# A change to a kernel

A Trainium2 kernel in Tile. Each change is traced through the code before it is run; then its result is given, and at the end why.

## The inputs

From the reference program:

~~~python
D_MODEL = 1024
BATCH = 1
SEQ = 512
DEPTH = 1
DEC_BATCH = 1
DEC_SEQ = 1024
PAST_LEN = 128
EPS = 1e-6
CHUNK = 64
CONV_K = 5
D_FF = 4 * D_MODEL
GLA_HEADS = 4
GLA_DK = D_MODEL // 16
GLA_DV = D_MODEL // 8
GLA_RANK = 16
GLA_NORMALIZER = 16.0
GDN_HEADS = 4
GDN_DH = D_MODEL // 8
SSD_DINNER = D_MODEL
SSD_HEADDIM = 64
SSD_HEADS = SSD_DINNER // SSD_HEADDIM
SSD_GROUPS = 2
SSD_HPG = SSD_HEADS // SSD_GROUPS
SSD_DSTATE = 64
GLA_QK = GLA_HEADS * GLA_DK
GLA_V = GLA_HEADS * GLA_DV
GDN_W = GDN_HEADS * GDN_DH
SSD_CONV_CH = SSD_DINNER + 2 * SSD_GROUPS * SSD_DSTATE
D_MIX = GLA_V + GDN_W + SSD_DINNER
IN_SPLITS = (GLA_QK, GLA_QK, GLA_V, GLA_V, 2 * GLA_RANK,
             3 * GDN_W, GDN_W, 2 * GDN_HEADS, 2 * GDN_HEADS,
             SSD_DINNER, SSD_CONV_CH, 2 * SSD_HEADS)
D_IN_PROJ = 2 * GLA_QK + 2 * GLA_V + 2 * GLA_RANK + 4 * GDN_W + 4 * GDN_HEADS + SSD_DINNER + SSD_CONV_CH + 2 * SSD_HEADS
kernel_name = "hymba_style_bidir_gla_gdn_ssd_encoder"
~~~

The reference program's inputs, by name, type and shape:

~~~text
x_prompt: float32 [1, 512, 1024]
x_sample: float32 [1, 1024, 1024]
norm_mix_w: float32 [1, 1024]
w_in: float32 [1, 1024, 5968]
gla_gk_up: float32 [1, 2, 16, 256]
gla_gk_bias: float32 [1, 2, 256]
gla_norm_w: float32 [1, 128]
gdn_conv_w: float32 [1, 5, 1536]
gdn_A_log: float32 [1, 2, 4]
gdn_dt_bias: float32 [1, 2, 4]
gdn_norm_w: float32 [1, 128]
ssd_conv_w: float32 [1, 5, 1280]
ssd_conv_b: float32 [1, 1280]
ssd_A_log: float32 [1, 2, 16]
ssd_dt_bias: float32 [1, 2, 16]
ssd_D: float32 [1, 16]
ssd_norm_w: float32 [1, 1024]
w_out: float32 [1, 2048, 1024]
norm_mlp_w: float32 [1, 1024]
w_up: float32 [1, 1024, 4096]
w_down: float32 [1, 4096, 1024]
norm_f_w: float32 [1024]
~~~

## The kernel

This version passes the check below. Parts that the changes do not touch are left out, as marked.

~~~python
import math
import heapq
from contextlib import ExitStack, contextmanager
import concourse.bass as bass
import concourse.tile as tile
from concourse import mybir
from concourse._compat import with_exitstack
F32 = mybir.dt.float32
F32R = mybir.dt.float32r
AF = mybir.ActivationFunctionType
ALU = mybir.AluOpType
PSUM = bass.MemoryType.PSUM
DRAM = bass.MemoryType.DRAM
P = 128
D = 1024
KT = 8
EPS = 1e-6
NEG = -1.0e30
LEAD = 47
WHOLE, HALVES = (slice(0, 512),), (slice(0, 256), slice(256, 512))
XN = 5
G_SMALL = 0
G_GDN = 1
G_SB, G_SC = 17, 18
G_SSD = 19
G_GLA = 35
NG = 47
C_NMIX, C_NMLP, C_NF = 0, 8, 16
C_GTAP = 24
C_STAP = 84
C_SBIAS = 134
C_GLAN, C_GDNN = 144, 145
C_SSDN, C_SSDD = 146, 154
C_GBIAS, C_ALOG, C_SGN, C_MDT, C_KEEP = 162, 163, 164, 165, 166
C_UPB = 167
NPK = 171
class Buf:
    def __init__(self, name, shape, dtype, ring=None, real=None, track=True):
        self.name, self.shape, self.dtype, self.ring, self.real, self.track = name, tuple(shape), dtype, ring, real, track
        self.acc = []
        self.slot = self.last = None
        self.left = 0
class V:
    def __init__(self, buf, off, ap, box, dmap, dtype):
        self.buf, self.off, self.ap, self.box, self.dmap, self.dtype = buf, off, tuple(ap), tuple(box), dmap, dtype
    @staticmethod
    def of(buf):
        ap, st = [], 1
        for n in reversed(buf.shape):
            ap.append((st, n))
            st *= n
        nd = len(buf.shape)
        return V(buf, 0, reversed(ap), [(0, n) for n in buf.shape], tuple(range(nd)), buf.dtype)
    @property
    def shape(self):
        return tuple(n for _, n in self.ap)
    def __getitem__(self, idx):
# ... lines 58 to 60 left out
        for i, (st, n) in enumerate(self.ap):
            x = idx[i] if i < len(idx) else slice(None)
            d = self.dmap[i]
            if isinstance(x, int):
# ... lines 65 to 82 left out
    def rearrange(self, pat, **sz):
        lhs, rhs = (self._parse(x) for x in pat.split("->"))
        one = {}
        assert len(lhs) == len(self.ap)
        for g, (st, n), d in zip(lhs, self.ap, self.dmap):
            known = math.prod(sz[k] for k in g if k in sz)
            for k in g:
                if k not in sz:
                    sz[k] = n // known
            cur = st * n if st else 0
            for k in g:
                cur = cur // sz[k] if st else 0
                one[k] = (cur, sz[k], d if len(g) == 1 else None)
        ap, dm = [], []
        for g in rhs:
            st, n, d = one[g[-1]]
            for k in reversed(g[:-1]):
                s2, n2, _ = one[k]
                assert n2 == 1 or s2 == st * n or n == 1, pat
                if n == 1:
                    st = s2
                n *= n2
            ap.append((st, n))
            dm.append(d if len(g) == 1 else None)
        return V(self.buf, self.off, ap, self.box, tuple(dm), self.dtype)
# ... lines 108 to 121 left out
    def to_broadcast(self, shape):
        ap = [(0, m) if n == 1 and m != 1 else (st, n) for (st, n), m in zip(self.ap, shape)]
        assert tuple(n for _, n in ap) == tuple(shape)
        return V(self.buf, self.off, ap, self.box, (None,) * len(ap), self.dtype)
    def bitcast(self, dt):
        return V(self.buf, self.off, self.ap, self.box, self.dmap, dt)
    def free(self):
        return math.prod(n for _, n in self.ap[1:])
    def real(self):
        r = bass.AP(tensor=self.buf.real.tensor, offset=self.off, ap=[list(x) for x in self.ap])
        return r if self.dtype == self.buf.dtype else r.bitcast(self.dtype)
# ... lines 133 to 136 left out
    def __init__(self, name, width, n, side, space=None, more=0, after=None, look=0):
        self.name, self.width, self.n, self.side, self.space, self.more, self.after, self.look = (
            name, width, n, side, space, more, after, look)
        self.base = n
        self.order = []
        self.next = 0
        self.slots = None
        self.blocked = []
TABLES = {AF.Tanh: ("exp_and_others",), AF.Exp: ("exp_and_others", "natural_log_exp_and_others"),
          AF.Ln: ("natural_log",), "Ln+Exp": ("natural_log_exp_and_others", "natural_log")}
class Rec:
    def __init__(self):
        self.ops, self.lane, self.rings, self.uid, self.shift = [], "dense", {}, 0, 0
    def ring(self, name, width, n, side="left", **kw):
        self.rings[name] = Ring(name, width, n, side, **kw)
    def tile(self, ring, shape, dtype=F32, name="t"):
        self.uid += 1
        r = self.rings[ring]
        assert math.prod(shape[1:]) <= r.width, (name, shape)
        b = Buf(f"{name}_{self.uid}", shape, dtype, r)
        r.order.append(b)
        return V.of(b)
    def engine(self, name):
        return Eng(self, name)
class Eng:
    def __init__(self, rec, name):
        self._rec, self._name = rec, name
# ... lines 164 to 202 left out
    def _covers(v):
        return math.prod(n for _, n in v.ap) == math.prod(h - l for l, h in v.box)
# ... lines 205 to 231 left out
def ports(o):
    vs = [x for x in list(o.args) + list(o.kw.values()) if isinstance(x, V)]
    ins = [v for v in vs[1:] if v.free() > 1 and not (v.buf.ring is not None and v.buf.ring.space is not None)]
    return len(ins) > (0 if o.eng == "gpsimd" else 1)
LAT = {
# ... lines 237 to 242 left out
SLOT = {"tensor": 200.0, "scalar": 160.0, "vector": 140.0, "gpsimd": 85.0, "sync": 950.0}
DMAISS, DMAGO, DMABW = 475.0, 650.0, 360.0
SLACK = 100.0
TABLE = 1283.0
PATIENCE = 6000.0
GAIN = 1000.0
PORTS = 0.45
URGENT, LOADS = 70, 400
SMALL, SHARE = 600.0, 1.5
AHEAD = dict(dense=500, sample=500, mix=100000)
def schedule(rec):
# ... lines 254 to 289 left out
    table = [None]
    small = [0.0]
    order = []
    def switch(o):
        return o.act is not None and table[0] not in o.act
# ... lines 295 to 324 left out
    def push(e, i):
        heapq.heappush(hot[e][ops[i].lane == "mix"], (ops[i].key, i))
    def pop(e):
        dense, mix = hot[e]
        if dense and mix:
            o = ops[dense[0][1]]
            f = fronts[o.lane]
            if e == "tensor":
                first = dense if small[0] > SMALL else mix
            else:
                first = mix if f and o.pos > f[-1].pos + (LOADS if e == "sync" else URGENT) else dense
        else:
            first = dense or mix
        return heapq.heappop(first)[1]
    def enable(o):
        f = fronts[o.lane]
        if o.eng != "tensor" and f and o.pos > f[-1].pos + AHEAD[o.lane] and any(
                b.ring is not None and b.slot is None for b in o.bufs.values()):
            heapq.heappush(early[o.lane], (o.pos, o.idx))
            return
        t = slots(o)
        if t is not None:
            for e in o.flex or (o.eng,):
                if e not in o.queued:
                    o.queued.add(e)
                    heapq.heappush(cold[e], (max(t, o.ready), o.idx))
    def unblock(r):
        w, r.blocked = [o for o in r.blocked if not o.done], []
        for o in w:
            if any(b.ring is r and b.slot is None and b.pos > r.next + r.look + 2 for b in o.bufs.values()):
                r.blocked.append(o)
            else:
                o.stuck = False
                enable(o)
# ... lines 359 to 363 left out
    while n < len(ops):
# ... lines 365 to 444 left out
        if e == "tensor":
            small[0] = max(0.0, small[0] + (SHARE * c if c < 150.0 else -c))
        order.append(o)
        o.done = True
# ... lines 449 to 480 left out
def replay(tc, rec, order, pools):
    nc = tc.nc
    def conv(x):
        return x.real() if isinstance(x, V) else x
    with tc.manual_schedule():
        for o in order:
            for b in o.new:
                b.real = pools(b).tile(list(b.shape), b.dtype, tag=f"{b.ring.name}{b.slot}", name=b.name, bufs=1)
            if o.load:
                nc.scalar.preload_act_table_set(o.load)
            getattr(getattr(nc, o.eng), o.meth)(*[conv(x) for x in o.args], **{k: conv(x) for k, x in o.kw.items()})
@with_exitstack
def kernel_body(ctx, tc, xp_t, xs_t, w_in, w_out, w_up, w_down, par, up, out_p, out_s):
    rec = Rec()
    PE, DVE, ACT, POOL, SP, ANY = (
        rec.engine(x) for x in ("tensor", "vector", "scalar", "gpsimd", "sync", "either"))
    cp = ctx.enter_context(tc.tile_pool(name="cp", bufs=1))
    dp = ctx.enter_context(tc.tile_pool(name="dp", bufs=1, space=DRAM))
# ... lines 499 to 508 left out
    def const(shape, name):
        return V.of(Buf(name, shape, F32, real=cp.tile(list(shape), F32, name=name)))
    def dram(shape, name):
        return V.of(Buf(name, shape, F32, real=dp.tile(list(shape), F32, name=name)))
    def ext(ap):
        return V.of(Buf(ap.tensor.name, ap.shape, F32, real=ap, track=False))
    xp_t, xs_t, w_in, w_out, w_up, w_down, par, up, out_p, out_s = (
        ext(x) for x in (xp_t, xs_t, w_in, w_out, w_up, w_down, par, up, out_p, out_s))
    page = lambda shape, name: rec.tile("p", shape, F32, name)
    small = lambda shape, name: rec.tile("s", shape, F32, name)
    psm = lambda shape, name: rec.tile("m", shape, F32, name)
    psd = lambda name: rec.tile("d", [P, 512], F32, name)
    tmp = lambda name: rec.tile("e", [P, 512], F32, name)
    @contextmanager
    def lane(x):
        old, rec.lane = rec.lane, x
        yield
        rec.lane = old
    @contextmanager
    def shifted(n):
        rec.shift += n
        yield
        rec.shift -= n
    def mm(o, l, r, start=True, stop=True, **kw):
        PE.matmul(o, l, r, start=start, stop=stop, **kw)
    def act(o, i, f, **kw):
        ACT.activation(o, i, f, **kw)
    def copy(o, i, **kw):
        ACT.activation(o, i, AF.Copy, **kw)
    def tt(e, o, a, b, op):
        e.tensor_tensor(o, a, b, op=op)
    MUL, ADD, SUB = ALU.mult, ALU.add, ALU.subtract
    def stt(o, a, sc, b, op0, op1):
        DVE.scalar_tensor_tensor(o, a, sc, b, op0=op0, op1=op1)
    def bc(ap, shape):
        return ap.to_broadcast(shape)
    ident = const([P, P], "ident")
    POOL.memset(ident, 0.0)
    POOL.affine_select(ident, ident, pattern=[[-1, P]], compare_op=ALU.not_equal, fill=1.0, base=0,
                       channel_multiplier=1)
    ones = const([P, P], "ones")
    DVE.memset(ones, 1.0)
    onesr = V.of(Buf("onesr", (P, P), F32R, real=cp.tile([P, P], F32R, name="onesr")))
    copy(onesr, ones)
    pk = const([P, NPK], "pk")
    SP.dma_start(pk, par)
# ... lines 555 to 573 left out
    def mkseq(name, x, out, n):
        s = Seq()
        s.name, s.x, s.out, s.n = name, x, out, n
        s.C, s.nb = n // P, n // 512
        s.raw = [dram([P, n], f"raw_{name}_{g}") for g in range(NG)]
        s.mix = [dram([P, n], f"mix_{name}_{g}") for g in range(16)]
# ... lines 580 to 582 left out
        s.shr = [dram([P, s.C, 2, P], f"shr_{name}_{h}") for h in range(4)]
        s.pkd = [[dram([P, s.C, 4, P], f"pkd_{name}_{h}_{d}") for d in range(2)] for h in range(4)]
        s.nd = [[dram([P, s.C, P], f"nd_{name}_{h}_{d}") for d in range(2)] for h in range(4)]
        s.zt = [dram([2, s.C, 4, 32, 32], f"zt_{name}_{h}") for h in range(4)]
        s.xt = [dram([2, s.C, 4, 32, 32], f"xt_{name}_{h}") for h in range(4)]
        s.et = const([P, 4, 2, s.C], f"et_{name}")
        s.colt = const([P, s.C, 4, 24], f"col_{name}")
# ... lines 590 to 592 left out
    def piece(src):
        w = rec.tile("w", [P, 2, 512], F32R, "w")
        split(src, w, ANY)
        return w
    def wtile(src, nk=KT):
        st = rec.tile("wst", [P, nk * P], F32, "wst")
        SP.dma_start(st, src)
        return [piece(st[:, k:k + 512]) for k in range(0, nk * P, 512)]
    def split(src, hl, e):
        copy(hl[:, 0, :], src)
        tt(e, hl[:, 1, :], src, hl[:, 0, :].bitcast(F32), SUB)
    def colsum(ps, src, *parts):
        copy(parts[0], src)
        tt(ANY, parts[1], src, parts[0].bitcast(F32), SUB)
        for i in range(2):
            mm(ps, onesr, parts[i], i == 0, i == 1)
    def colsum_page(ps, src):
        colsum(ps, src, *(rec.tile("p", [P, 512], F32R, "cs") for _ in range(2)))
    def unit(ps, w, hs, nk=KT):
        n = 0
        for k in range(nk):
            a, b = (w[k // 4][:, i, k % 4 * P:(k % 4 + 1) * P] for i in range(2))
            hh, hl = hs[k][:, 0, :], hs[k][:, 1, :]
            for l, r in ((a, hh), (a, hl), (b, hh)):
                mm(ps, l, r, n == 0, n == 3 * nk - 1)
                n += 1
    def rsq(ps, dst, scale, b=None, room=None):
        act(dst, ps, AF.Ln, bias=eps, scale=scale, tables="Ln+Exp")
        act(dst, dst, AF.Exp, scale=-0.5, bias=(b if b is not None else 0.0))
        if room is not None:
            stt(room, dst, -0.5 * scale, dst, MUL, MUL)
            stt(room, ps, EPS / scale, room, ADD, MUL)
            stt(dst, room, 1.5, dst, ADD, MUL)
    def rms(src, sums=((DVE, (0, 1, 2, 3, 4, 5, 6)), (DVE, (7,))), n=512):
# ... lines 627 to 636 left out
        ps = psd("nps")[:, 0:n]
        mm(ps, ones, acc[0], True, False)
        mm(ps, ones, acc[1], False, True)
        rsq(ps, acc[0], 1.0 / D, room=acc[1])
        return acc[0]
    def norm_split(src, wcol, r=None):
        out = []
        for k in range(KT):
            h = tmp("nh")
            if r is None:
                DVE.tensor_scalar(h, src(k), col(wcol + k), None, op0=MUL)
            else:
                stt(h, src(k), col(wcol + k), r, MUL, MUL)
            hl = rec.tile("q4", [P, 2, 512], F32R, "h")
            split(h, hl, ANY)
            out.append(hl)
        return out
    def load(s, b, between=None):
        xt = []
        for k2 in range(4):
            x = rec.tile("q4", [P, 2, 512], F32, "xt")
            SP.dma_start(x, s.x[2 * k2:2 * k2 + 2, :, b * 512:(b + 1) * 512].rearrange("k p t -> p k t"))
            xt.append(x)
            if k2 == 0 and between:
                between()
        return lambda k: xt[k // 2][:, k % 2, :]
    def in_proj(p, s):
        n, rp, rs = [0], [], []
        def half():
            n[0] += 1
            return rec.tile("x" if n[0] <= XN else "q4", [P, 2, 512], F32R, "h")
        def features_prompt():
            x, h = [], []
            for k2 in range(4):
                x.append(rec.tile("q4", [P, 2, 512], F32, "xt"))
                SP.dma_start(x[k2], p.x[2 * k2:2 * k2 + 2].rearrange("k p t -> p k t"))
                for k in (2 * k2, 2 * k2 + 1):
                    hl, v = half(), x[k2][:, k % 2, :]
                    copy(hl[:, 0, :], v, scale=col(C_NMIX + k))
                    stt(hl[:, 1, :], v, col(C_NMIX + k), hl[:, 0, :].bitcast(F32), MUL, SUB)
                    h.append(hl)
            return x, h
        def sample_rms(b):
# ... lines 680 to 687 left out
            colsum(ps, acc, *(rec.tile("e", [P, 512], F32R, "cs") for _ in range(2)))
# ... lines 689 to 691 left out
        def features_sample(b):
            h = []
            r = sample_rms(b)
            for k in range(KT):
                v = tmp("xs")
                SP.dma_start(v, s.x[k, :, b * 512:(b + 1) * 512])
                stt(v, v, col(C_NMIX + k), r, MUL, MUL)
                hl = half()
                split(v, hl, ANY)
                h.append(hl)
            return h
        def out(q, g, b, w, h):
            ps = psd("ip")
            unit(ps, w, h)
            v = tmp("ev")
            if q is p:
                tt(DVE, v, ps, rp[0], MUL)
            else:
                copy(v, ps)
            SP.dma_start(q.raw[g][:, b * 512:(b + 1) * 512], v)
        w = wtile(w_in[0])
        x, hp = features_prompt()
        hs = []
        for g in range(LEAD):
# ... lines 716 to 720 left out
            if g == 0:
                rs.append(rec.tile("q4", [P, 2, 512], F32, "rb"))
# ... lines 723 to 729 left out
    def gates(s, b):
        sl = slice(b * 512, (b + 1) * 512)
        p = page([P, 512], "gp")
        SP.dma_start(p, s.raw[G_SMALL][:, sl])
        bs = slice(4 * b, 4 * b + 4)
        keep = page([64, 4, P], "keep")
        POOL.memset(keep, 1.0)
# ... lines 737 to 745 left out
        DVE.tensor_scalar(u, e, 1.0, None, op0=ADD)
# ... lines 747 to 752 left out
        tt(DVE, l, l, u, SUB)
        stt(l, y, 0.0, l, ALU.max, ADD)
        g = e
        DVE.tensor_scalar(g, l, coef[0:64, :], None, op0=MUL)
        DVE.tensor_scalar(l, l, 1.0e-18, None, op0=ALU.max)
        act(l, l, AF.Ln, tables="Ln+Exp")
        DVE.tensor_scalar(l, l, pk[0:64, C_MDT:C_MDT + 1], None, op0=MUL)
        cum = page([64, 4, P], "cum")
        fl = lambda t: t.rearrange("p c t -> p (c t)")
        kf, cf = fl(keep), fl(cum)
        DVE.tensor_tensor_scan(cf[0:32, :], kf[0:32, :], g[0:32, :], 0.0, op0=MUL, op1=ADD)
        DVE.tensor_tensor_scan(cf[32:64, ::-1], kf[32:64, ::-1], g[32:64, ::-1], 0.0, op0=MUL, op1=ADD)
        SP.dma_start(s.cumd[:, sl], cf)
        qa = page([P, 4, P], "qa")
        l3 = l.rearrange("p (c t) -> p c t", t=P)
        tt(DVE, qa[0:64], l3, cum, SUB)
        tt(DVE, l3[0:32], qa[0:32], bc(cum[0:32, :, P - 1:P], [32, 4, P]), ADD)
        tt(DVE, l3[32:64], qa[32:64], bc(cum[32:64, :, 0:1], [32, 4, P]), ADD)
        DVE.tensor_scalar(l, l, 80.0, None, op0=ALU.min)
        act(qa[64:128], l3, AF.Exp)
        pt = psm([P, 4, P], "pt")
        for c in range(4):
            PE.transpose(pt[:, c, :], qa[:, c, :], ident)
        copy(s.colt[:, bs], pt.rearrange("p c (g x) -> p c g x", x=32)[:, :, :, 0:24])
        for d in range(2):
            act(s.ecol[:, bs, d, :], s.colt[:, bs, d, 16:24], AF.Exp, scale=-1.0)
        DVE.tensor_scalar(s.neg[:, bs], s.ecol[:, bs, :, 0:4], -1.0, None, op0=MUL)
        ut = page([P, 512], "upt")
        for j in range(2):
            SP.dma_start(ut[64 + 32 * j:96 + 32 * j, :], up)
        for h in range(4):
            if h % 2 == 0:
                pus = [psm([P, 512], "up") for _ in range(2)]
                for j in range(2):
                    r = slice(64 + 32 * j, 96 + 32 * j)
                    mm(pus[j], ut[r, (h + j) * P:(h + j + 1) * P], p[r, :])
            pu = pus[h % 2]
            a = page([P, 512], "la")
            act(a, pu, AF.Abs, bias=col(C_UPB + h))
            act(a, a, AF.Exp, scale=-1.0)
            act(a, a, AF.Ln, bias=1.0, tables="Ln+Exp")
            v = page([P, 512], "lv")
            DVE.tensor_scalar(v, pu, col(C_UPB + h), 0.0, op0=ADD, op1=ALU.min)
            tt(DVE, v, v, a, SUB)
            SP.dma_start(s.lsd[h][:, sl], v)
    def conv(s, g, b, tap, bias):
        x = page([P, 516], "cx")
        lo, hi = 512 * b - 2, 512 * b + 514
        a, z = max(lo, 0), min(hi, s.n)
        if a > lo:
            POOL.memset(x[:, 0:a - lo], 0.0)
        if z < hi:
            POOL.memset(x[:, z - lo:516], 0.0)
        SP.dma_start(x[:, a - lo:z - lo], s.raw[g][:, a:z])
        y = page([P, 512], "cy")
        act(y, x[:, 0:512], AF.Identity, scale=tap(0), bias=(bias if bias is not None else zero))
        for i in range(1, 5):
            stt(y, x[:, i:i + 512], tap(i), y, MUL, ADD)
        t = x[:, 0:512]
        act(t, y, AF.Tanh)
        stt(y, t, 1.0, y, ADD, MUL)
        return y
    def rows(dst, s, r, b):
        src = s.cumd[r:r + 1, b * 512:(b + 1) * 512]
        SP.dma_start(dst, bc(src.rearrange("(o r) t -> o r t", o=1), [dst.shape[0], 1, 512]).rearrange("p r t -> p (r t)"))
    def mask(ap, d, fill):
        sg = 1 if d == 0 else -1
        POOL.affine_select(ap, ap, pattern=[[0, 4], [sg, P]], compare_op=ALU.is_ge, fill=fill, base=0,
                           channel_multiplier=-sg)
    def transp(f):
        pt = psm([P, 4, P], "tp")
        for c in range(4):
            PE.transpose(pt[:, c, :], f[:, c * P:(c + 1) * P], ident)
        return pt
    def to_tok(f, name="tok"):
        pt = transp(f)
        t = page([P, 4, P], name)
        copy(t, pt)
        return t
    def silu2(z):
        t = page([P, 512], "sz")
        act(t, z, AF.Tanh, scale=0.5)
        stt(z, t, 1.0, z, ADD, MUL)
    def head_out(s, b, o, gg, wcol, kt):
        sl = slice(b * 512, (b + 1) * 512)
        sq = page([P, 512], "hs")
        act(sq, o, AF.Square)
        ps = psm([P, 512], "hps")
        colsum_page(ps, sq)
        rsq(ps, sq, 1.0 / P)
        tt(DVE, sq, o, sq, MUL)
        gt = page([P, 512], "hg")
        SP.dma_start(gt, s.raw[gg][:, sl])
        silu2(gt)
        stt(gt, sq, wcol, gt, MUL, MUL)
        SP.dma_start(s.mix[kt][:, sl], gt)
    def states(s, dec, nh, dS):
        C = s.C
        m = P * C
        POOL.memset(dec[0:64, :, C - 1:C], 0.0)
        POOL.memset(dec[64:128, :, 0:1], 0.0)
        w = P // nh
        d0 = rec.tile("q", [P, nh, w, C], F32, "d0")
        copy(d0, bc(dec.rearrange("p h (o c) -> p h o c", o=1), [P, nh, w, C]))
        POOL.memset(dS[0:64, :, C - 1:C], 0.0)
        POOL.memset(dS[64:128, :, 0:1], 0.0)
        Sx = rec.tile("q", [P, P, C], F32, "Sx")
        POOL.memset(Sx[0:64, 0, 0:1], 0.0)
        POOL.memset(Sx[64:128, P - 1, C - 1:C], 0.0)
        f0 = d0.rearrange("p h x c -> p (h x c)")
        f1, fx = dS.rearrange("p x c -> p (x c)"), Sx.rearrange("p x c -> p (x c)")
        DVE.tensor_tensor_scan(fx[0:64, 1:m], f0[0:64, 0:m - 1], f1[0:64, 0:m - 1], 0.0, op0=MUL, op1=ADD)
        DVE.tensor_tensor_scan(fx[64:128, m - 2::-1], f0[64:128, m - 1:0:-1], f1[64:128, m - 1:0:-1], 0.0,
                               op0=MUL, op1=ADD)
        return Sx
    def gdn_pre(s, h, b):
        g0 = G_GDN + 4 * h
        sl = slice(b * 512, (b + 1) * 512)
        bs = slice(4 * b, 4 * b + 4)
        vf = conv(s, g0 + 2, b, lambda i: gtap(8 + h, i), None)
        vt = to_tok(vf)
        SP.dma_start(s.shr[h][:, bs, 1, :], vt)
        kf = conv(s, g0 + 1, b, lambda i: gtap(4 + h, i), None)
        qf = conv(s, g0, b, lambda i: gtap(h, i), None)
        for f, b_ in ((kf, None), (qf, lnq)):
            sq = page([P, 512], "l2")
            act(sq, f, AF.Square)
            ps = psm([P, 512], "l2p")
            colsum_page(ps, sq)
            rsq(ps, sq, 1.0, b_)
            tt(DVE, f, f, sq, MUL)
        SP.dma_start(s.shr[h][:, bs, 0, :], kf.rearrange("p (c t) -> p c t", t=P))
        kt = transp(kf)
        for d in range(2):
            kd = page([P, 4, P], "kd")
            wc = 64 + d * 32 + 16 + h
            tt(DVE, kd, kt, bc(s.colt[:, bs, wc // 32, wc % 32:wc % 32 + 1], [P, 4, P]), MUL)
            SP.dma_start(s.pkd[h][d][:, bs, 3, :], kd)
        L, N, A = [], [], []
        for d in range(2):
            R = page([P, 4, P], "R")
            rows(R.rearrange("p c t -> p (c t)"), s, d * 32 + 16 + h, b)
            e = page([P, 4, P], "eR")
            act(e, R, AF.Exp)
            POOL.tensor_copy(s.et[:, h, d, bs], e[:, :, (P - 1) * (1 - d)])
            tt(POOL, e, qf.rearrange("p (c t) -> p c t", t=P), e, MUL)
            SP.dma_start(s.pkd[h][d][:, bs, 2, :], e)
            mask(R, d, NEG)
            for c in range(4):
                cx = d * 32 + 16 + h
                act(R[:, c, :], R[:, c, :], AF.Exp, bias=s.colt[:, 4 * b + c, cx // 32, cx % 32:cx % 32 + 1])
            L.append(R)
            N.append(page([P, 4, P], "N"))
            A.append(page([P, 4, P], "A"))
        for c2 in range(2):
            ps = psm([P, 2, 2, P], "kk")
            for c in range(2):
                t0 = (2 * c2 + c) * P
                mm(ps[:, c, 0, :], kf[:, t0:t0 + P], kf[:, t0:t0 + P])
                mm(ps[:, c, 1, :], kf[:, t0:t0 + P], qf[:, t0:t0 + P])
            ls = slice(2 * c2, 2 * c2 + 2)
            for d in range(2):
                for c in range(2):
                    cl = 2 * c2 + c
                    stt(N[d][:, cl, :], ps[:, c, 0, :], s.ecol[:, 4 * b + cl, d, 4 + h:5 + h], L[d][:, cl, :], MUL, MUL)
                tt(DVE, A[d][:, ls, :], ps[:, :, 1, :], L[d][:, ls, :], MUL)
        for d in range(2):
            SP.dma_start(s.nd[h][d][:, bs, :], N[d])
            SP.dma_start(s.pkd[h][d][:, bs, 0, :], A[d])
            Dg = small([P, 4, 32], "Dg")
            for q in range(4):
                qs = slice(32 * q, 32 * q + 32)
                copy(Dg[qs], N[d][qs, :, qs])
            if d == 1:
                Dt = small([P, 4, 32], "Dt")
                DVE.transpose(Dt.rearrange("p c x -> p (c x)"), Dg.rearrange("p c x -> p (c x)"))
                Dg = Dt
            SP.dma_start(s.zt[h][d, bs].rearrange("c q r x -> (q r) c x"), Dg)
    def gdn_inv(s, hs):
        ni = 8 * s.C
        m = ni * len(hs)
        Z = rec.tile("q", [m, 32, 32], F32, "Z")
        X = rec.tile("q", [m, 32, 32], F32, "X")
        T = page([m, 256], "T")
        for i, h in enumerate(hs):
            SP.dma_start(Z[i * ni:(i + 1) * ni], s.zt[h].rearrange("d c q r x -> (d c q) r x"))
        POOL.memset(X, 0.0)
        POOL.memset(X.rearrange("p r x -> p (r x)")[:, ::33], 1.0)
        for r in range(31, 0, -1):
            w = 32 - r
            t3 = T[:, :r * w].rearrange("p (a b) -> p a b", b=w)
            tt(DVE, t3, bc(Z[:, 0:r, r:r + 1], [m, r, w]), bc(X[:, r:r + 1, r:], [m, r, w]), MUL)
            tt(DVE, X[:, 0:r, r:], X[:, 0:r, r:], t3, SUB)
        for i, h in enumerate(hs):
            SP.dma_start(s.xt[h].rearrange("d c q r x -> (d c q) r x"), X[i * ni:(i + 1) * ni])
    def gdn_merge(s, h, d, b):
        bs = slice(4 * b, 4 * b + 4)
        N = page([P, 4, P], "Nm")
        SP.dma_start(N, s.nd[h][d][:, bs])
        I0 = small([P, 4, 32], "I0")
        SP.dma_start(I0, s.xt[h][d, bs].rearrange("c q r x -> (q r) c x"))
        I1 = small([P, 4, 32], "I1")
        DVE.transpose(I1.rearrange("p c x -> p (c x)"), I0.rearrange("p c x -> p (c x)"))
        Yb, Yt = (I0, I1) if d == 0 else (I1, I0)
        t = page([P, 4, P], "TT")
        POOL.memset(t, 0.0)
        q32 = lambda q: slice(32 * q, 32 * q + 32)
        for q in range(4):
            copy(t[q32(q), :, q32(q)], Yb[q32(q)])
        pairs = ((0, 1), (2, 3)) if d == 0 else ((1, 0), (3, 2))
        ha, hb = (0, 1) if d == 0 else (1, 0)
        p12 = psm([P, 4, 4, 32], "q12")
        p1, p2 = p12[:, 0], p12[:, 1]
        for c in range(4):
            for x, y in pairs:
                mm(p1[q32(y), c, :], N[q32(x), c, q32(y)], Yt[q32(x), c, :], tile_position=(32 * x, 32 * y))
        q1 = small([P, 4, 32], "q1")
        for x, y in pairs:
            copy(q1[q32(y)], p1[q32(y)])
        p2 = psm([P, 4, 32], "q2")
        for c in range(4):
            for x, y in pairs:
                mm(p2[q32(x), c, :], q1[q32(y), c, :], Yb[q32(y), c, :], tile_position=(32 * y, 32 * x))
                mm(p2[q32(y), c, :], Yb[q32(y), c, :], q1[q32(y), c, :], tile_position=(32 * y, 32 * y))
        yt = page([P, 4, 64], "yt")
        x, y = pairs[ha]
        xa, xb = slice(32 * (x % 2), 32 * (x % 2) + 32), slice(32 * (y % 2), 32 * (y % 2) + 32)
        POOL.memset(yt[q32(x), :, xb], 0.0)
        copy(yt[q32(x), :, xa], Yt[q32(x)])
        copy(yt[q32(y), :, xb], Yt[q32(y)])
        DVE.tensor_scalar(yt[q32(y), :, xa], p2[q32(y)], -1.0, None, op0=MUL)
        for x, y in pairs:
            DVE.tensor_scalar(t[q32(x), :, q32(y)], p2[q32(x)], -1.0, None, op0=MUL)
        sa, sb = slice(64 * ha, 64 * ha + 64), slice(64 * hb, 64 * hb + 64)
        p3 = psm([P, 4, 64], "q3")
        for c in range(4):
            mm(p3[sb, c, :], N[sa, c, sb], yt[sa, c, :])
        q3 = page([P, 4, 64], "q3")
        copy(q3[sb], p3[sb])
        p4 = psm([P, 4, 64], "q4")
        for c in range(4):
            mm(p4[sa, c, :], q3[sb, c, :], t[sb, c, sb])
        DVE.tensor_scalar(t[sa, :, sb], p4[sa], -1.0, None, op0=MUL)
        SP.dma_start(s.pkd[h][d][:, bs, 1, :], t)
    def gdn_chain(s, hs):
        C = s.C
        o = {(h, b): page([P, 4, P], "o") for h in hs for b in range(s.nb)}
        S = {}
        for st in range(C):
            last = st == C - 1
            W = []
            for h in hs:
                for d in range(2):
                    c = st if d == 0 else C - 1 - st
                    pk_ = page([P, 4, P], "pk")
                    SP.dma_start(pk_, s.pkd[h][d][:, c])
                    sh = page([P, 2, P], "sh")
                    SP.dma_start(sh, s.shr[h][:, c])
                    W.append((h, d, c, [pk_[:, i, :] for i in range(4)], sh[:, 0, :], sh[:, 1, :]))
            rr, U = {}, {}
            for h, d, c, pk_, kf, vtok in W:
                rr[h, d] = vtok
                if st:
                    p1 = psm([P, P], "ks")
                    mm(p1, kf, S[h, d])
                    rr[h, d] = small([P, P], "r")
                    stt(rr[h, d], p1, s.neg[:, c, d, h:h + 1], vtok, MUL, ADD)
            for h, d, c, (A, TT, QD, kd), kf, vtok in W:
                p2 = psm([P, P], "tr")
                mm(p2, TT, rr[h, d])
                U[h, d] = small([P, P], "U")
                copy(U[h, d], p2, scale=s.ecol[:, c, d, 4 + h:5 + h])
            for h, d, c, (A, TT, QD, kd), kf, vtok in W:
                Sd = S.get((h, d))
                p3 = psm([P, P], "o")
                if st:
                    mm(p3, Sd, QD, True, False)
                if not last:
                    p4 = psm([P, P], "ds")
                    mm(p4, kd, U[h, d])
                    Sn = small([P, P], "S")
                    if st:
                        stt(Sn, Sd, s.et[:, h, d, c:c + 1], p4, MUL, ADD)
                    else:
                        DVE.tensor_copy(Sn, p4)
                    S[h, d] = Sn
                mm(p3, U[h, d], A, st == 0, True)
                oc = o[h, c // 4][:, c % 4, :]
                if st < C // 2:
                    copy(oc, p3)
                else:
                    tt(DVE, oc, oc, p3, ADD)
        for h in hs:
            for b in range(s.nb):
                head_out(s, b, o[h, b].rearrange("p c t -> p (c t)"), G_GDN + 4 * h + 3, hn[:, 1:2], 4 + h)
    def gdn_heads(s, hs):
        for h in hs:
            for b in range(s.nb):
                gdn_pre(s, h, b)
    def gdn_solve(s, hs):
        gdn_inv(s, hs)
        for h in hs:
            for d in range(2):
                for b in range(s.nb):
                    gdn_merge(s, h, d, b)
    def ssd(s):
        blk = range(s.nb)
        Bf = [conv(s, G_SB, b, lambda i: stap(8, i), sbias(8)) for b in blk]
        Cf = [conv(s, G_SC, b, lambda i: stap(9, i), sbias(9)) for b in blk]
        Btok = [to_tok(Bf[b]) for b in blk]
        pc = []
        for b in blk:
            pc.append([psm([P, 4, P], "cbp") for _ in range(2)])
            for c in range(4):
                cs = slice(c * P, (c + 1) * P)
                for g in range(2):
                    gs = slice(64 * g, 64 * g + 64)
                    mm(pc[b][g][:, c, :], Bf[b][gs, cs], Cf[b][gs, cs])
            for g in range(2):
                cbt = page([P, 4, P], "cb")
                copy(cbt, pc[b][g])
                pc[b][g] = cbt
        for g in range(2):
            gs = slice(64 * g, 64 * g + 64)
            Cd, cb, acc = [], [], []
            for b in blk:
                cd = page([P, 512], "Cd")
                for hf in range(2):
                    copy(cd[64 * hf:64 * hf + 64, :], Cf[b][gs, :])
                Cd.append(cd)
                cb.append(pc[b][g])
                acc.append(page([P, 512], "acc"))
            for t in range(4 * g, 4 * g + 4):
                ssd_tile(s, g, t, Btok, Cd, cb, acc)
            for b in blk:
                ps = psm([P, 512], "gps")
                colsum_page(ps, acc[b])
                rsq(ps, acc[b], 1.0 / 2048)
                SP.dma_start(s.rbs[g][:, b * 512:(b + 1) * 512], acc[b])
    def ssd_tile(s, g, t, Btok, Cd, cb, acc):
        C = s.C
        blk = range(s.nb)
        xf = [conv(s, G_SSD + 2 * t, b, lambda i: stap(t, i), sbias(t)) for b in blk]
        xtok = [to_tok(xf[b]) for b in blk]
        dS = rec.tile("q", [P, 2, 64, C], F32, "dS")
        dec = small([P, 2, C], "dec")
        Cx = {}
        for b in blk:
            ps = psm([P, 2, 2, 2, 64], "ds")
            Xw = [page([P, 2, 2, 2, 64], "Xw") for _ in range(2)]
            for hh in range(2):
                x = page([P, 4, P], "Cx")
                for d in range(2):
                    rows(x[64 * d:64 * d + 64].rearrange("p c t -> p (c t)"), s, d * 32 + 2 * t + hh, b)
                act(x, x, AF.Exp)
                POOL.tensor_copy(dec[0:64, hh, 4 * b:4 * b + 4], x[0:64, :, P - 1])
                POOL.tensor_copy(dec[64:128, hh, 4 * b:4 * b + 4], x[64:128, :, 0])
                tt(DVE, x, x, Cd[b].rearrange("p (c t) -> p c t", t=P), MUL)
                Cx[b, hh] = x
            for c2 in range(2):
                for d in range(2):
                    w0 = 64 + d * 32 + 2 * t
                    cs = slice(4 * b + 2 * c2, 4 * b + 2 * c2 + 2)
                    w = s.colt[:, cs, w0 // 32, w0 % 32:w0 % 32 + 2].rearrange("p c (h o) -> p c h o", o=1)
                    tt(POOL if d else DVE, Xw[c2][:, :, :, d, :],
                       xtok[b][:, 2 * c2:2 * c2 + 2].rearrange("p c (h x) -> p c h x", x=64), bc(w, [P, 2, 2, 64]), MUL)
                for j in range(2):
                    mm(ps[64 * j:64 * j + 64, c2].rearrange("p h d x -> p (h d x)"), Btok[b][:, 2 * c2 + j, 64 * g:64 * g + 64],
                       Xw[c2][:, j].rearrange("p h d x -> p (h d x)"))
            for j in range(2):
                for d in range(2):
                    copy(dS[64 * d:64 * d + 64, :, :, 4 * b + j:4 * b + 4:2].rearrange("p h x c -> p c h x"),
                         ps[64 * j:64 * j + 64, :, :, d, :])
        Sx = states(s, dec, 2, dS.rearrange("p h x c -> p (h x) c"))
        for b in blk:
            sl = slice(b * 512, (b + 1) * 512)
            ps = psm([P, 4, P], "y")
            eb = []
            for hh in range(2):
                E = []
                for d in range(2):
                    R = page([P, 4, P], "E")
                    cx = d * 32 + 2 * t + hh
                    rows(R.rearrange("p c t -> p (c t)"), s, cx, b)
                    mask(R, d, NEG)
                    for c in range(4):
                        act(R[:, c, :], R[:, c, :], AF.Exp, bias=s.colt[:, 4 * b + c, cx // 32, cx % 32:cx % 32 + 1])
                    E.append(R)
                tt(DVE, E[0], E[0], E[1], ADD)
                tt(DVE, E[0], E[0], cb[b], MUL)
                eb.append(E[0])
            for c in range(4):
                for first in (True, False):
                    for hh in range(2):
                        hs = slice(64 * hh, 64 * hh + 64)
                        if first:
                            mm(ps[hs, c, :], Sx[:, hs, 4 * b + c], Cx[b, hh][:, c, :], True, False)
                        else:
                            mm(ps[hs, c, :], xtok[b][:, c, hs], eb[hh][:, c, :], False, True)
            z = page([P, 512], "z")
            SP.dma_start(z, s.raw[G_SSD + 2 * t + 1][:, sl])
            y = page([P, 512], "y")
            stt(y, xf[b], col(C_SSDD + t), ps.rearrange("p c t -> p (c t)"), MUL, ADD)
            silu2(z)
            tt(DVE, z, z, y, MUL)
            SP.dma_start(s.mix[8 + t][:, sl], z)
            if t % 4 == 0:
                act(acc[b], z, AF.Square)
            else:
                act(y, z, AF.Square)
                tt(DVE, acc[b], acc[b], y, ADD)
    def gla_head(s, h):
        C = s.C
        blk = range(s.nb)
        g0 = G_GLA + 6 * (h // 2)
        hr = 64 * (h % 2)
        mid, tot, ko = (small([P, C], x) for x in ("mid", "tot", "ko"))
        qd, kd, vtok = [], [], []
        dS = rec.tile("q", [P, P, C], F32, "dS")
        keepg = page([P, 4, P], "keepg")
        POOL.memset(keepg, 1.0)
        POOL.memset(keepg[0:64, :, 0:1], 0.0)
        POOL.memset(keepg[64:128, :, P - 1:P], 0.0)
        for b in blk:
            sl = slice(b * 512, (b + 1) * 512)
            bs = slice(4 * b, 4 * b + 4)
            vf = page([P, 512], "vf")
            SP.dma_start(vf, s.raw[g0 + 2 + 2 * (h % 2)][:, sl])
            vtok.append(to_tok(vf))
            q, k, g, G = (page([P, 4, P], x) for x in ("q", "k", "g", "G"))
            fl = lambda t: t.rearrange("p c t -> p (c t)")
            SP.dma_start(fl(g), s.lsd[h][:, sl])
            for hf in range(2):
                hs = slice(64 * hf, 64 * hf + 64)
                SP.dma_start(fl(q)[hs], s.raw[g0][hr:hr + 64, sl])
                SP.dma_start(fl(k)[hs], s.raw[g0 + 1][hr:hr + 64, sl])
            kf, gf, Gf = fl(keepg), fl(g), fl(G)
            DVE.tensor_tensor_scan(Gf[0:64, :], kf[0:64, :], gf[0:64, :], 0.0, op0=MUL, op1=ADD)
            DVE.tensor_tensor_scan(Gf[64:128, ::-1], kf[64:128, ::-1], gf[64:128, ::-1], 0.0, op0=MUL, op1=ADD)
            POOL.tensor_copy(mid[0:64, bs], G[0:64, :, 63])
            POOL.tensor_copy(mid[64:128, bs], G[64:128, :, 64])
            POOL.tensor_copy(tot[0:64, bs], G[0:64, :, P - 1])
            POOL.tensor_copy(tot[64:128, bs], G[64:128, :, 0])
            tt(DVE, G, G, bc(mid[:, bs].rearrange("p (c o) -> p c o", o=1), [P, 4, P]), SUB)
            tt(DVE, ko[:, bs], tot[:, bs], mid[:, bs], SUB)
            sc = 1.0 / 16.0
            for x in (ko, mid, tot):
                act(x[:, bs], x[:, bs], AF.Exp, scale=sc)
            act(g, G, AF.Exp, scale=sc)
            act(G, G, AF.Exp, scale=-sc)
            stt(q, g, 0.125, q, MUL, MUL)
            tt(DVE, k, G, k, MUL)
            qd.append(q)
            kd.append(k)
            ktok = to_tok(fl(k))
            ps = psm([P, 4, P], "ds")
            for c in range(4):
                mm(ps[:, c, :], ktok[:, c, :], vtok[b][:, c, :])
            tt(DVE, dS[:, :, bs].rearrange("p x c -> p c x"), ps,
               bc(ko[:, bs].rearrange("p (c o) -> p c o", o=1), [P, 4, P]), MUL)
        Sx = states(s, tot.rearrange("p (h c) -> p h c", h=1), 1, dS)
        tt(DVE, Sx, Sx, bc(mid.rearrange("p (o c) -> p o c", o=1), [P, P, C]), MUL)
        for b in blk:
            pa = [psm([P, 4, P], "at") for _ in range(2)]
            for c in range(4):
                for d in range(2):
                    dh = slice(64 * d, 64 * d + 64)
                    mm(pa[d][:, c, :], kd[b][dh, c, :], qd[b][dh, c, :])
            at = []
            for d in range(2):
                a = page([P, 4, P], "at")
                copy(a, pa[d])
                mask(a, d, 0.0)
                at.append(a)
            tt(DVE, at[0], at[0], at[1], ADD)
            ps = psm([P, 4, P], "o")
            for c in range(4):
                mm(ps[:, c, :], vtok[b][:, c, :], at[0][:, c, :], True, False)
                mm(ps[:, c, :], Sx[:, :, 4 * b + c], qd[b][:, c, :], False, True)
            copy(at[1], ps)
            head_out(s, b, at[1].rearrange("p c t -> p (c t)"), g0 + 3 + 2 * (h % 2), hn[:, 0:1], h)
    def tail(s):
        blk = range(s.nb)
        sl = lambda b: slice(b * 512, (b + 1) * 512)
        x2 = [[rec.tile("q4", [P, 2, 512], F32, "x2") for _ in range(4)] for _ in blk]
        xk = lambda b, k: x2[b][k // 2][:, k % 2, :]
        for hf in range(2):
            rbs, hh = [], []
            for b in blk:
                if hf:
                    rbs.append(rec.tile("q4", [P, 2, 512], F32, "rb"))
                    for g in range(2):
                        SP.dma_start(rbs[b][:, g, :], s.rbs[g][:, sl(b)])
                hh.append([])
                for k in range(KT):
                    f = tmp("mf")
                    SP.dma_start(f, s.mix[hf * 8 + k][:, sl(b)])
                    if hf:
                        stt(f, f, hn[:, 2 + k:3 + k], rbs[b][:, k // 4, :], MUL, MUL)
                    m = rec.tile("q4", [P, 2, 512], F32R, "m")
# ... lines 1253 to 1267 left out
        for fb in range(8):
            acts = [[] for _ in blk]
            for f in range(4):
                w = wtile(w_up[4 * fb + f])
                for b in blk:
# ... lines 1273 to 1276 left out
                    a = rec.tile("q4", [P, 2, 512], F32R, "a")
# ... lines 1278 to 1299 left out
    def relu2(r, z, rr):
        stt(r, z, 0.0, rr, ALU.max, MUL)
        act(r, r, AF.Square)
    sp_ = mkseq("p", xp_t, out_p, 512)
    ss_ = mkseq("s", xs_t, out_s, 1024)
    def mixers(s):
        for b in range(s.nb):
            gates(s, b)
        per = 2 if s.nb == 2 else 4
        for h0 in range(0, 4, per):
            gdn_heads(s, range(h0, h0 + per))
            gdn_solve(s, range(h0, h0 + per))
        for h0 in (0, 2):
            gdn_chain(s, (h0, h0 + 1))
        ssd(s)
        for h in range(4):
            gla_head(s, h)
# ... lines 1317 to 1323 left out
    order, _ = schedule(rec)
    left = ctx.enter_context(tc.tile_pool(name="left", bufs=1))
    psum = ctx.enter_context(tc.tile_pool(name="psum", bufs=1, space=PSUM))
    late = [ExitStack() for _ in range(2)]
    right = {}
    def opened(x, close=()):
        if x not in right:
            for i in close:
                late[i].close()
            right[x] = (ctx if x == "rest" else late[x != "mix"]).enter_context(
                tc.tile_pool(name=x, bufs=1, side="right", reuse_waits="tile"))
        return right[x]
    opened("mix")
    opened("features")
    def pools(b):
        r = b.ring
        if r.space is not None:
            return psum
        if r.name == "x":
            return right["features"]
        if b.slot >= r.base:
            return opened("more", (1,)) if r.side == "right" else opened("rest", (1, 0))
        return left if r.side == "left" else right["mix"]
    replay(tc, rec, order, pools)
def _layout(a):
# ... lines 1349 to 1354 left out
    z = lambda n: np.zeros((1024, n), f)
    small = []
    for d in range(2):
        small += [cols(o_dt + 16 * d, 16), cols(o_aa + 4 * d, 4), cols(o_be + 4 * d, 4), z(8)]
    small += [cols(o_lr, 32)] * 2
    gs = [np.concatenate(small, axis=1)]
    for h in range(4):
        gs += [cols(o_qkv + j * 512 + 128 * h) for j in range(3)] + [cols(o_dg + 128 * h)]
# ... lines 1363 to 1397 left out
    for h in range(4):
        for d in range(2):
            par[64 * d:64 * d + 64, C_UPB + h] = a["gla_gk_bias"][0, d, 64 * h:64 * h + 64]
            up[16 * d:16 * d + 16, 128 * h + 64 * d:128 * h + 64 * d + 64] = a["gla_gk_up"][0, d, :, 64 * h:64 * h + 64]
    xt = lambda x: np.ascontiguousarray(x[0].T).reshape(8, 128, -1)
    arrs = dict(xp_t=xt(a["x_prompt"]), xs_t=xt(a["x_sample"]), w_in=w_in, w_out=wo, w_up=wu, w_down=wd,
                par=par, up=up)
    return {k: np.ascontiguousarray(v) for k, v in arrs.items()}
def kernel(**inputs):
# ... lines 1407 to 1413 left out
    for name, a in _layout({k: _np.asarray(v) for k, v in inputs.items()}).items():
        arrays[f"in_{name}_dram"] = a
        args.append(nc.dram_tensor(f"in_{name}_dram", a.shape, _mybir.dt.from_np(a.dtype), kind="ExternalInput").ap())
    for i, n in enumerate((512, 1024)):
        args.append(nc.dram_tensor(f"out_{i}_dram", (8, 128, n), F32, kind="ExternalOutput").ap())
# ... lines 1419 to 1424 left out
~~~

## The check

Each version is built for the chip and then run in the instruction-level simulator with its race detector on. The run must end, and the outputs must be finite and agree with the reference within bounds. A version can fail by a data race, a semaphore race, a deadlock, NaN or inf, wrong values, a read of memory that it has not written, or a refusal by the build. The simulator fills memory that was never written with NaN and refuses most reads of bytes that still belong to an earlier tile. Tile gives a tile its slot at its first write; tiles of one tag take their slots in the order in which the code first writes them, while other ready work may be reordered; a deadlock over slots is found when the kernel is built.

## Change 1, to the kernel above

~~~diff
--- before.py
+++ after.py
@@ -945,55 +945,63 @@
             tt(DVE, X[:, 0:r, r:], X[:, 0:r, r:], t3, SUB)
         for i, h in enumerate(hs):
             SP.dma_start(s.xt[h].rearrange("d c q r x -> (d c q) r x"), X[i * ni:(i + 1) * ni])
-    def gdn_merge(s, h, d, b):
+    def gdn_merge(s, h, b):
         bs = slice(4 * b, 4 * b + 4)
-        N = page([P, 4, P], "Nm")
-        SP.dma_start(N, s.nd[h][d][:, bs])
-        I0 = small([P, 4, 32], "I0")
-        SP.dma_start(I0, s.xt[h][d, bs].rearrange("c q r x -> (q r) c x"))
-        I1 = small([P, 4, 32], "I1")
-        DVE.transpose(I1.rearrange("p c x -> p (c x)"), I0.rearrange("p c x -> p (c x)"))
-        Yb, Yt = (I0, I1) if d == 0 else (I1, I0)
-        t = page([P, 4, P], "TT")
-        POOL.memset(t, 0.0)
         q32 = lambda q: slice(32 * q, 32 * q + 32)
-        for q in range(4):
-            copy(t[q32(q), :, q32(q)], Yb[q32(q)])
-        pairs = ((0, 1), (2, 3)) if d == 0 else ((1, 0), (3, 2))
-        ha, hb = (0, 1) if d == 0 else (1, 0)
-        p12 = psm([P, 4, 4, 32], "q12")
-        p1, p2 = p12[:, 0], p12[:, 1]
+        N, Yb, Yt, t = [], [], [], []
+        for d in range(2):
+            N.append(page([P, 4, P], "Nm"))
+            SP.dma_start(N[d], s.nd[h][d][:, bs])
+            I0 = small([P, 4, 32], "I0")
+            SP.dma_start(I0, s.xt[h][d, bs].rearrange("c q r x -> (q r) c x"))
+            I1 = small([P, 4, 32], "I1")
+            DVE.transpose(I1.rearrange("p c x -> p (c x)"), I0.rearrange("p c x -> p (c x)"))
+            Yb.append(I1 if d else I0)
+            Yt.append(I0 if d else I1)
+            t.append(page([P, 4, P], "TT"))
+            POOL.memset(t[d], 0.0)
+            for q in range(4):
+                copy(t[d][q32(q), :, q32(q)], Yb[d][q32(q)])
+        pairs = (((0, 1), (2, 3)), ((1, 0), (3, 2)))
+        each = [(d, x, y) for i in range(2) for d in range(2) for x, y in pairs[d][i:i + 1]]
+        p1 = psm([P, 4, 32], "q1")
         for c in range(4):
-            for x, y in pairs:
-                mm(p1[q32(y), c, :], N[q32(x), c, q32(y)], Yt[q32(x), c, :], tile_position=(32 * x, 32 * y))
+            for d, x, y in each:
+                mm(p1[q32(y), c, :], N[d][q32(x), c, q32(y)], Yt[d][q32(x), c, :], tile_position=(32 * x, 32 * y))
         q1 = small([P, 4, 32], "q1")
-        for x, y in pairs:
-            copy(q1[q32(y)], p1[q32(y)])
-        p2 = psm([P, 4, 32], "q2")
+        copy(q1, p1)
+        p2 = psm([P, 2, 4, 32], "q2")
         for c in range(4):
-            for x, y in pairs:
-                mm(p2[q32(x), c, :], q1[q32(y), c, :], Yb[q32(y), c, :], tile_position=(32 * y, 32 * x))
-                mm(p2[q32(y), c, :], Yb[q32(y), c, :], q1[q32(y), c, :], tile_position=(32 * y, 32 * y))
+            for d, x, y in each:
+                mm(p2[q32(x), d, c, :], q1[q32(y), c, :], Yb[d][q32(y), c, :], tile_position=(32 * y, 32 * x))
+                mm(p2[q32(y), d, c, :], Yb[d][q32(y), c, :], q1[q32(y), c, :], tile_position=(32 * y, 32 * y))
+        half = lambda d: (slice(64 * d, 64 * d + 64), slice(64 - 64 * d, 128 - 64 * d))
         yt = page([P, 4, 64], "yt")
-        x, y = pairs[ha]
-        xa, xb = slice(32 * (x % 2), 32 * (x % 2) + 32), slice(32 * (y % 2), 32 * (y % 2) + 32)
-        POOL.memset(yt[q32(x), :, xb], 0.0)
-        copy(yt[q32(x), :, xa], Yt[q32(x)])
-        copy(yt[q32(y), :, xb], Yt[q32(y)])
-        DVE.tensor_scalar(yt[q32(y), :, xa], p2[q32(y)], -1.0, None, op0=MUL)
-        for x, y in pairs:
-            DVE.tensor_scalar(t[q32(x), :, q32(y)], p2[q32(x)], -1.0, None, op0=MUL)
-        sa, sb = slice(64 * ha, 64 * ha + 64), slice(64 * hb, 64 * hb + 64)
+        for d in range(2):
+            x, y = pairs[d][d]
+            xa, xb = slice(32 * (x % 2), 32 * (x % 2) + 32), slice(32 * (y % 2), 32 * (y % 2) + 32)
+            POOL.memset(yt[q32(x), :, xb], 0.0)
+            copy(yt[q32(x), :, xa], Yt[d][q32(x)])
+            copy(yt[q32(y), :, xb], Yt[d][q32(y)])
+            DVE.tensor_scalar(yt[q32(y), :, xa], p2[q32(y), d], -1.0, None, op0=MUL)
+            for x, y in pairs[d]:
+                DVE.tensor_scalar(t[d][q32(x), :, q32(y)], p2[q32(x), d], -1.0, None, op0=MUL)
         p3 = psm([P, 4, 64], "q3")
         for c in range(4):
-            mm(p3[sb, c, :], N[sa, c, sb], yt[sa, c, :])
+            for d in range(2):
+                sa, sb = half(d)
+                mm(p3[sb, c, :], N[d][sa, c, sb], yt[sa, c, :])
         q3 = page([P, 4, 64], "q3")
-        copy(q3[sb], p3[sb])
+        copy(q3, p3)
         p4 = psm([P, 4, 64], "q4")
         for c in range(4):
-            mm(p4[sa, c, :], q3[sb, c, :], t[sb, c, sb])
-        DVE.tensor_scalar(t[sa, :, sb], p4[sa], -1.0, None, op0=MUL)
-        SP.dma_start(s.pkd[h][d][:, bs, 1, :], t)
+            for d in range(2):
+                sa, sb = half(d)
+                mm(p4[sa, c, :], q3[sb, c, :], t[d][sb, c, sb])
+        for d in range(2):
+            sa, sb = half(d)
+            DVE.tensor_scalar(t[d][sa, :, sb], p4[sa], -1.0, None, op0=MUL)
+            SP.dma_start(s.pkd[h][d][:, bs, 1, :], t[d])
     def gdn_chain(s, hs):
         C = s.C
         o = {(h, b): page([P, 4, P], "o") for h in hs for b in range(s.nb)}
@@ -1052,9 +1060,8 @@
     def gdn_solve(s, hs):
         gdn_inv(s, hs)
         for h in hs:
-            for d in range(2):
-                for b in range(s.nb):
-                    gdn_merge(s, h, d, b)
+            for b in range(s.nb):
+                gdn_merge(s, h, b)
     def ssd(s):
         blk = range(s.nb)
         Bf = [conv(s, G_SB, b, lambda i: stap(8, i), sbias(8)) for b in blk]
~~~

### Trace

1. The diff, hunk by hunk.
- Hunk 1, head: `gdn_merge` loses `d`. `N`, `Yb`, `Yt`, `t` become lists over both directions: 2 "Nm" and 2 "TT" pages in ring "p", 2 `I0` and 2 `I1` in ring "s".
- `p12` is replaced by one `p1 = psm([P, 4, 32], "q1")`, written for all four tuples of `each`. `copy(q1, p1)` reads all 128 partitions.
- `p2` becomes `[P, 2, 4, 32]` with a `d` index, one PSUM tile for both directions.
- `yt`, `p3`, `q3`, `p4` are shared by the directions through `half(d)`. `copy(q3, p3)` reads the whole tile.
- Hunk 2: `gdn_solve` drops its `d` loop.

2. The list `each`. For i=0 it gives (0,0,1), (1,1,0); for i=1 it gives (0,2,3), (1,3,2). As (d,x,y), the y values are 1, 0, 3, 2 and the x values are 0, 1, 2, 3.

3. Is `p1` written everywhere before `copy(q1, p1)`? For each c in 0..3 the outputs are `p1[q32(y), c, :]`, on partitions 32-63, 0-31, 96-127, 64-95. All four quadrants and all 4×32 columns are written once, 512 bytes per partition. Quadrant y holds the product for the direction that owns that y: d=0 owns 1 and 3, d=1 owns 0 and 2. The later read `q1[q32(y), c, :]` uses the same y with the same d, so each direction reads its own product. Every `mm` has `start=True, stop=True`; the Trainium skill, "PSUM — Partial Sum Buffer", states that such a matmul clears bits and leaves other data in place, and nothing here accumulates.

4. Do the `p1` matmuls meet in a bank × quadrant from different row tiles? Positions (row, column) are (0,32), (32,0), (64,96), (96,64) for every c. Quadrant 1 is only written from row tile 0, quadrant 0 from row 32, quadrant 3 from row 64, quadrant 2 from row 96. One row tile per quadrant, so this tile is clean. Start partitions match `tile_position=(32 * x, 32 * y)`: operands at 32x, output at 32y.

5. The old `p2`, as a baseline. For d=0, pair (0,1) wrote quadrants 0 and 1 from row tile 32, and pair (2,3) wrote quadrants 2 and 3 from row tile 96. For d=1, a separate tile took quadrants 1 and 0 from row 0, and 3 and 2 from row 64. Each quadrant of a bank saw a single row tile.

6. The new `p2`. Its free size is 2×4×32 = 256 fp32 = 1024 bytes, inside one 2 KiB bank; d=0 holds columns 0-127 and d=1 columns 128-255. Trip c=0:
- (0,0,1): row 32 → quadrant 0, columns 0-31; row 32 → quadrant 1, columns 0-31.
- (1,1,0): row 0 → quadrant 1, columns 128-159; row 0 → quadrant 0, columns 128-159.
- (0,2,3): row 96 → quadrants 2 and 3, columns 0-31.
- (1,3,2): row 64 → quadrants 3 and 2, columns 128-159.
Trip c=2 uses columns 64-95 and 192-223, trip c=3 columns 96-127 and 224-255, with the same rows and quadrants.

7. Is that a bank conflict? The second matmul of (0,0,1), `tile_position=(32 * y, 32 * y)` = (32,32), and the first of (1,1,0), `tile_position=(32 * y, 32 * x)` = (0,32), are adjacent in the code. Both write quadrant 1 of the same bank, from row tiles 32 and 0. The Trainium skill, "PSUM — Partial Sum Buffer", states that different row tiles may not access one bank at the same time, that software has to synchronise them, and that two such writes of one tiling mode into one bank × quadrant raise the collision error at four or more fp32 columns. These have 32 columns. Disjoint columns do not help, since the unit is bank × quadrant. The Trainium skill, "TensorE: Matmul & The Clock Gate", states that matmuls in distinct row groups run concurrently, starting a few ns apart, so program order does not separate them.

8. Does anything order the pair? Tile gives two TensorE instructions queue order only, which does not cover row tiles sharing a bank. Both matmuls read `q1`, written by the single `copy(q1, p1)`, plus `Yb[0]` or `Yb[1]`, which exist earlier; neither reads what the other writes, so no semaphore wait falls between them. The kernel's own dependency and scheduling code is partly left out; the printed `mm` lines carry no wait and the byte ranges are disjoint. Interleaving other matmuls by `schedule` adds no completion wait. All four quadrants have the same fault (rows 32/0 on quadrants 0 and 1, rows 96/64 on quadrants 2 and 3), on every c and every call. The conflict stands.

9. Reads of `p2`. `p2[q32(y), d]` with `pairs[d][d]` is y=1 for d=0 and y=2 for d=1; `p2[q32(x), d]` is x=0,2 for d=0 and x=1,3 for d=1. Each d writes all four quadrants of its column half, so these reads are of written data, and all are on DVE.

10. The shared `yt`. `pairs[0][0]` = (0,1): quadrant 0 gets `xa` = 0:32 by copy and `xb` = 32:64 by memset; quadrant 1 gets 32:64 by copy and 0:32 from `p2`. `pairs[1][1]` = (3,2): `xa` = 32:64, `xb` = 0:32, filling quadrants 3 and 2. This equals the old `pairs[ha]` with ha = d. `half(0)` = (0:64, 64:128) and `half(1)` = (64:128, 0:64), the old `sa, sb`. `yt[sa]` is fully written for its own direction. The memset on POOL targets SBUF, which is legal.

11. `p3` and `p4`. For `p3`, d=0 has rows 0:64 → partitions 64:128 and d=1 has rows 64:128 → partitions 0:64. For `p4`, d=0 has rows 64:128 → 0:64 and d=1 rows 0:64 → 64:128. Two row tiles share each bank but in disjoint quadrants, each quadrant fed by one row tile. `copy(q3, p3)` finds all 128 partitions × 256 columns written. `t[d][sb, c, sb]` reads diagonal copies, the memset zeros and the `p2` block, all written above under the same `t[d]`.

12. Slots. One call now holds 6 pages (2 N, 2 t, `yt`, `q3`) and 5 small tiles, against 4 and 3 before. The ring sizes and `slots` are left out, so the total cannot be formed. PSUM use falls from 8 tiles to 4 per (h, b), each at most 256 fp32, within the 512 that `psm` already serves.

13. Weighing. The arithmetic, indices and coverage match the old code, so values and unwritten reads give no fault. The slot growth is a possible problem with no printed evidence. The `p2` sharing is structural: the first `gdn_merge` call puts row tiles 32 and 0 on one bank × quadrant with nothing between them. The remaining doubt is whether the build refuses it before the run or the detector lets it through. The forecast is a PSUM bank conflict among the `p2` matmuls, reported as a data race.

Verdict before the run: it fails with a data race (chance of passing: 22 in 100).

### Result

The version failed with a data race.

~~~text
PsumBankConflict: PSUM bank conflict (core 0): PE WRITE(q2_807_2881) and the earlier PE WRITE(q2_807_2881) both use PSUM bank 5, partitions 32-63, and nothing orders them: the earlier instruction is PE instruction #1068 and engine PE is only synchronized with PE instructions through #1048. PSUM collision: two Tensor Engine matmuls from different row tiles (stationary operands at SBUF partitions 32 and 0, tiling mode 32x32) write the same PSUM bank quadrant (partitions 32-63 and 32-63) without ordering. The PE array runs different row tiles of one tiling mode concurrently; on trn2 this is NRT error 1004 (PSUM_COLLISION) at 4 or more fp32 columns per matmul and silently wrong sums at 1-2 columns.
Prior Instruction I-2884 :  PE Matmult out=[dt.float32@q2_807_2881_set+8192:[[256, 32], [1, 32]]] in=[dt.float32@q1_806_2868_set+4096:[[128, 32], [1, 32]], dt.float32@I0_798_2771_set+4096:[[128, 32], [1, 32]]] start_tensor_calc=True stop_tensor_calc=True tile_size=(32, 32) tile_position=(32, 32) 
Current Instruction I-2885 :  PE Matmult out=[dt.float32@q2_807_2881_set+8320:[[256, 32], [1, 32]]] in=[dt.float32@I1_803_2832_set:[[128, 32], [1, 32]], dt.float32@q1_806_2868_set:[[128, 32], [1, 32]]] start_tensor_calc=True stop_tensor_calc=True tile_size=(32, 32) tile_position=(0, 32) 
~~~

## Trying a fix

Steps 6 to 8 found this fault. Prior I-2884 at (32, 32) writes `q2_807_2881` at +8192; current I-2885 at (0, 32) writes +8320. With 256 columns per partition both start at partition 32, d=0 at column 0 and d=1 at column 128. A repair needs one `q2` tile per direction.

~~~diff
--- before.py
+++ after.py
@@ -971,9 +971,9 @@
         q1 = small([P, 4, 32], "q1")
         copy(q1, p1)
-        p2 = psm([P, 2, 4, 32], "q2")
+        p2 = [psm([P, 4, 32], "q2") for _ in range(2)]
         for c in range(4):
             for d, x, y in each:
-                mm(p2[q32(x), d, c, :], q1[q32(y), c, :], Yb[d][q32(y), c, :], tile_position=(32 * y, 32 * x))
-                mm(p2[q32(y), d, c, :], Yb[d][q32(y), c, :], q1[q32(y), c, :], tile_position=(32 * y, 32 * y))
+                mm(p2[d][q32(x), c, :], q1[q32(y), c, :], Yb[d][q32(y), c, :], tile_position=(32 * y, 32 * x))
+                mm(p2[d][q32(y), c, :], Yb[d][q32(y), c, :], q1[q32(y), c, :], tile_position=(32 * y, 32 * y))
         half = lambda d: (slice(64 * d, 64 * d + 64), slice(64 - 64 * d, 128 - 64 * d))
         yt = page([P, 4, 64], "yt")
@@ -984,7 +984,7 @@
             copy(yt[q32(x), :, xa], Yt[d][q32(x)])
             copy(yt[q32(y), :, xb], Yt[d][q32(y)])
-            DVE.tensor_scalar(yt[q32(y), :, xa], p2[q32(y), d], -1.0, None, op0=MUL)
+            DVE.tensor_scalar(yt[q32(y), :, xa], p2[d][q32(y)], -1.0, None, op0=MUL)
             for x, y in pairs[d]:
-                DVE.tensor_scalar(t[d][q32(x), :, q32(y)], p2[q32(x), d], -1.0, None, op0=MUL)
+                DVE.tensor_scalar(t[d][q32(x), :, q32(y)], p2[d][q32(x)], -1.0, None, op0=MUL)
         p3 = psm([P, 4, 64], "q3")
         for c in range(4):
~~~

Two live PSUM tiles never share a bank, so each bank quadrant of `q2` again takes one row tile: 32 or 96 for d=0, 0 or 64 for d=1. `p1`, `p3` and `p4` already keep row tiles in separate quadrants. A call now takes five PSUM tiles, with two `q2` live together; `gates` already holds two `up` tiles together. The larger count of pages and small tiles is untested, but `gdn_chain` asks for more. A pass is likely. Chance of passing: 90 in 100.

The patched version passed the check.

The run confirms the repair in the simulator; the patched version was not run on a chip. It is a cure: each `q2` quadrant has one row tile again, and the patched lines add no wait. The try's "needs one `q2` tile per direction" is too strict: a wait that orders the two row tiles would also repair the fault. It gives up only the merged `q2`, so an (h, b) takes five PSUM tiles, not four. The forecast's "untested" is false: the failing version, with the same pages and small tiles, had passed the build, where slot deadlocks are found.

## Why change 1 failed

The rule that decides the case is in the Trainium skill, "PSUM — Partial Sum Buffer": two TensorE writes from different row tiles of one tiling mode into one bank × quadrant need ordering by software, even in disjoint columns. With 32 columns a chip would be exposed to that collision too (not run). Before the change, a separate "q2" tile per direction protected the same two `mm` lines, since it gave each quadrant one row tile.

The trace in hindsight. Steps 6 to 8 decided it, and they hold: step 7 named the very pair that the message reports.

Step 8 rested partly on left-out scheduling code, and step 12 on unprinted ring sizes and `slots`. The result settles step 13's doubt: the build accepted the kernel and the detector reported the pair. The growth in pages and small tiles remains in the patched version and caused no deadlock there.

To carry over. When tiled matmuls write one PSUM tile, list the row position of every matmul per bank × 32-partition quadrant. Two different row tiles of one tiling mode that write one quadrant with nothing to order them can collide, even in disjoint columns; separate PSUM tiles, separate quadrants or a wait keep them apart.
